# A change to a kernel

A Trainium2 kernel in Tile. Each change is traced through the code before it is run; then its result is given, and at the end why.

## The inputs

From the reference program:

~~~python
D_MODEL = 1024
BATCH = 1
SEQ = 1024
DEPTH = 1
RET_HEADS = 4
RET_HEAD_DIM = 128
RET_WIDTH = RET_HEADS * RET_HEAD_DIM
RET_CHUNK = 128
ROPE_BASE = 10000.0
SGU_GROUPS = 4
SGU_GROUP_DIM = 128
SGU_WIDTH = SGU_GROUPS * SGU_GROUP_DIM
SGU_CHUNK = 128
MIX_WIDTH = RET_WIDTH + SGU_WIDTH
PROJ_WIDTH = 4 * RET_WIDTH + 2 * SGU_WIDTH
D_FF = 2816
CONV_WIDTH = 3
EPS = 1e-6
kernel_name = "hymba_style_retention_sgu_convffn"
_first_inputs = setup_inputs
_narrow_inputs = setup_inputs
_drawn_inputs = setup_inputs
def setup_inputs(seed: int = 0) -> dict:
    key = jax.random.key(seed)
    ks = jax.random.split(key, 16)
    f32 = jnp.float32
    nrm = lambda k, shape, scale: jax.random.normal(k, shape, f32) * scale
    return {
        "x": nrm(ks[0], (BATCH, SEQ, D_MODEL), 1.0),
        "mix_norm_g": 1.0 + nrm(ks[1], (DEPTH, D_MODEL), 0.01),
        "w_in": nrm(ks[2], (DEPTH, D_MODEL, PROJ_WIDTH), D_MODEL ** -0.5),
        "ret_norm_g": 1.0 + nrm(ks[3], (DEPTH, RET_WIDTH), 0.01),
        "sgu_ln_g": 1.0 + nrm(ks[4], (DEPTH, SGU_GROUPS, SGU_GROUP_DIM), 0.01),
        "sgu_ln_b": nrm(ks[5], (DEPTH, SGU_GROUPS, SGU_GROUP_DIM), 0.01),
        "sgu_w_s": nrm(ks[6], (DEPTH, SGU_GROUPS, SGU_CHUNK, SGU_CHUNK), SGU_CHUNK ** -0.5),
        "sgu_b_s": 1.0 + nrm(ks[7], (DEPTH, SGU_GROUPS, SGU_CHUNK), 0.01),
        "w_out": nrm(ks[8], (DEPTH, MIX_WIDTH, D_MODEL), MIX_WIDTH ** -0.5),
        "ffn_norm_g": 1.0 + nrm(ks[9], (DEPTH, D_MODEL), 0.01),
        "w_up": nrm(ks[10], (DEPTH, D_MODEL, 2 * D_FF), D_MODEL ** -0.5),
        "conv_w": nrm(ks[11], (DEPTH, CONV_WIDTH, 2 * D_FF), CONV_WIDTH ** -0.5),
        "conv_b": nrm(ks[12], (DEPTH, 2 * D_FF), 0.01),
        "w_down": nrm(ks[13], (DEPTH, D_FF, D_MODEL), D_FF ** -0.5),
        "final_norm_g": 1.0 + nrm(ks[14], (D_MODEL,), 0.01),
    }
def setup_inputs(seed=0):
    import zlib
    import numpy as np
    out = dict(_first_inputs(seed))
    spreads = {}
    factors = {'mix_norm_g': 5.241,
     'ret_norm_g': 8.0,
     'sgu_ln_g': 8.0,
     'sgu_ln_b': 8.0,
     'sgu_b_s': 8.0,
     'ffn_norm_g': 8.0,
     'conv_b': 8.0,
     'final_norm_g': 5.738}
    for name, (base, spread) in spreads.items():
        noise = np.random.default_rng([zlib.crc32(name.encode()), seed]).standard_normal(out[name].shape)
        drawn = base * np.exp(spread * noise) if base else spread * noise
        out[name] = __import__('jax').numpy.asarray(drawn.astype(out[name].dtype))
    for name, factor in factors.items():
        out[name] = (out[name] * factor).astype(out[name].dtype)
    return out
def setup_inputs(seed=0):
    out = dict(_narrow_inputs(seed))
    wider = {'ret_norm_g': 8.2,
     'sgu_ln_g': 11.4,
     'sgu_ln_b': 10.43,
     'sgu_b_s': 8.06,
     'ffn_norm_g': 5.55,
     'conv_b': 5.52,
     'final_norm_g': 6.42}
    for name, times in wider.items():
        mean = out[name].mean()
        out[name] = (mean + times * (out[name] - mean)).astype(out[name].dtype)
    return out
def setup_inputs(seed=0):
    import zlib
    import numpy as np
    out = dict(_drawn_inputs(seed))
    spreads = {}
    factors = {}
    for name, (base, spread) in spreads.items():
        noise = np.random.default_rng([zlib.crc32(name.encode()), seed]).standard_normal(out[name].shape)
        drawn = base * np.exp(spread * noise) if base else spread * noise
        out[name] = __import__('jax').numpy.asarray(drawn.astype(out[name].dtype))
    for name, factor in factors.items():
        out[name] = (out[name] * factor).astype(out[name].dtype)
    return out
~~~

## The kernel

This version passes the check below.

~~~python
import math
from contextlib import ExitStack
import numpy as np
import concourse.bass as bass
import concourse.tile as tile
from concourse import mybir
from concourse._compat import with_exitstack
F32 = mybir.dt.float32
F32R = mybir.dt.float32r
AF = mybir.ActivationFunctionType
ALU = mybir.AluOpType
P = 128
D = 1024
S = 1024
KT = D // P
NCH = S // P
NH = 4
NG = 4
FF = 2816
FT = FF // P
HALF = 512
EPS = 1e-6
PAIR = (P, 2, HALF)
KH = FT // 2
NB = 4 * KH
def host_constants():
    f = np.float32
    half = P // 2
    inv = np.power(10000.0, -np.arange(half) / half).astype(f)
    ang = (np.arange(S, dtype=f)[:, None] * inv[None, :]).astype(f)
    cos, sin = np.cos(ang).astype(f), np.sin(ang).astype(f)
    cosT = np.concatenate([cos.T, cos.T], 0)
    sinT = np.concatenate([sin.T, -sin.T], 0)
    lg = np.log(f(1.0) - np.power(f(2.0), f(-5.0) - np.arange(NH, dtype=f))).astype(f)
    pos = np.arange(P, dtype=f)
    diff = pos[None, :] - pos[:, None]
    scale = f(P ** -0.5)
    dm = np.where(diff[None] >= 0, np.exp(lg[:, None, None] * np.maximum(diff, f(0))[None]), f(0)).astype(f)
    maskT = (dm * scale).transpose(1, 0, 2)
    kdec = (np.exp(lg[:, None] * (f(P) - f(1) - pos)[None]).astype(f) * scale).T
    qdec = np.exp(lg[:, None] * (pos + f(1))[None]).astype(f)
    cdec = np.exp(lg * f(P)).astype(f)
    tri = (pos[:, None] <= pos[None, :]).astype(f)
    return {
        "mq": np.ascontiguousarray(np.stack([maskT, np.broadcast_to(qdec[None], (P, NH, P))], 2).astype(f)),
        "rope": np.ascontiguousarray(np.stack([cosT, sinT], 1).astype(f)),
        "kdec": np.ascontiguousarray(kdec.astype(f)),
        "tri": tri,
        "ident": np.eye(P, dtype=f),
        "cdec": [float(c) for c in cdec],
    }
HC = host_constants()
VEC = {"g1": (0, 8), "g2": (8, 8), "gf": (16, 8), "gr": (24, 4), "lng": (28, 4), "kdec": (32, 4), "cw": (36, 132), "cb": (168, 44)}
NVEC = 212
@with_exitstack
def decoder_layer(ctx, tc, io, out):
    nc = tc.nc
    cp = ctx.enter_context(tc.tile_pool(name="cp", bufs=1))
    up = ctx.enter_context(tc.tile_pool(name="up", bufs=38))
    hp = ctx.enter_context(tc.tile_pool(name="hp", bufs=4))
    wp = ctx.enter_context(tc.tile_pool(name="wp", bufs=3))
    sp = ctx.enter_context(tc.tile_pool(name="sp", bufs=2))
    pp = ctx.enter_context(tc.tile_pool(name="pp", bufs=4, space=bass.MemoryType.PSUM))
    dp = ctx.enter_context(tc.tile_pool(name="dp", bufs=1, space=bass.MemoryType.DRAM))
    def U(name, dt=F32, shape=(P, 1024)):
        return up.tile(list(shape), dt, tag="u", name=name)
    def H(name, shape=(P, 512)):
        return hp.tile(list(shape), F32, tag="h", name=name)
    def A(name):
        return pp.tile([P, HALF], F32, tag="acc", name=name, bufs=5)
    def M(name, shape=(P, 512)):
        return pp.tile(list(shape), F32, tag="sm", name=name, bufs=3)
    def W(name):
        return wp.tile([P, 8, P], F32, tag="w", name=name, bufs=4)
    vec = cp.tile([P, NVEC], F32, name="vec")
    ident = cp.tile([P, P], F32, name="ident")
    ones = cp.tile([P, P], F32, name="ones")
    tri = cp.tile([P, P], F32, name="tri")
    epst = cp.tile([P, 1], F32, name="epst")
    mhalf = cp.tile([P, 8], F32, name="mhalf")
    rc1 = cp.tile([P, 8], F32, name="rc1")
    def V(key, j=None):
        o, n = VEC[key]
        return vec[:, o:o + n] if j is None else vec[:, o + j:o + j + 1]
    hs = lambda t, h: t[:, h * HALF:(h + 1) * HALF]
    cut = lambda n: slice(n * P, (n + 1) * P)
    def split_w(src, name, tile=None, eng=None):
        n = src.shape[1]
        if tile:
            wh, wl = tile(name + "h"), tile(name + "l")
        else:
            wh = wp.tile([P, 8, P], F32R, tag="wh", name=name + "h")
            wl = wp.tile([P, 8, P], F32R, tag="wl", name=name + "l")
        nc.scalar.activation(wh[:, :n], src, AF.Copy)
        (eng or nc.vector).tensor_tensor(wl[:, :n], src, wh[:, :n].bitcast(F32), ALU.subtract)
        return wh, wl
    def load_w(src, name, n=KT, tile=None):
        w = W(name)
        nc.sync.dma_start(w[:, :n], src)
        return split_w(w[:, :n], name, tile)
    def split(src, name):
        h, l = U(name + "h", F32R, src.shape), U(name + "l", F32R, src.shape)
        nc.scalar.activation(h, src, AF.Copy)
        nc.vector.tensor_tensor(l, src, h.bitcast(F32), ALU.subtract)
        return h, l
    def mm(ps, w, r):
        wh, wl = w
        n = len(r)
        for k in range(n):
            rh, rl = r[k]
            for t, (a, b) in enumerate(((wh, rh), (wh, rl), (wl, rh))):
                a = a[k] if isinstance(a, list) else a[:, k]
                nc.tensor.matmul(ps, a, b, start=(k == 0 and t == 0), stop=(k == n - 1 and t == 2))
    def product(ps, w, r, start):
        wh, wl = w
        n = len(r)
        todo = [(wh, k, b) for k in range(n) for b in r[k]] + [(wl, k, r[k][0]) for k in range(n)]
        for i, (a, k, b) in enumerate(todo):
            nc.tensor.matmul(ps, a[:, k], b, start=(start and i == 0), stop=(i == 3 * n - 1), skip_group_check=not start)
    def UW(name):
        return U(name, F32, (P, 8, P))
    class Unit:
        def __init__(u, ws, R, name, tile=W, kh=4):
            u.wa, u.wb = ws
            u.kh = kh
            u.a = [u.wa[:, o:o + kh] for o in (0, kh)] if not isinstance(u.wa, list) else u.wa
            u.R, u.name, u.tile = R, name, tile
        def sub(u, o, a, b, op=ALU.subtract, eng=None):
            (eng or nc.vector).tensor_tensor(o, a, b, op)
        def prep(u, src, key, eng=None):
            h, l = split_w(src, u.name + key, eng=eng)
            return [(h[:, o:o + u.kh], l[:, o:o + u.kh]) for o in range(0, src.shape[1], u.kh)]
        def prep_a(u, eng=None):
            u.La = u.prep(u.wa, "a", eng)
        def sums_s(u, eng=None):
            k = u.kh
            u.s = s = u.tile(u.name + "s")[:, :2 * k]
            u.sub(s[:, :k], u.wb[:, :k], u.wb[:, k:], ALU.add, eng)
            u.sub(s[:, k:], s[:, :k], u.a[0], eng=eng)
        def split_s(u):
            u.Ls = u.prep(u.s, "b")
        def prep_s(u):
            u.sums_s()
            u.split_s()
        def sums_t(u, eng=None):
            k = u.kh
            u.t = t = u.tile(u.name + "t")[:, :2 * k]
            u.sub(t[:, k:], u.a[1], u.s[:, k:], eng=eng)
            u.sub(t[:, :k], u.a[0], u.wb[:, :k], eng=eng)
        def split_t(u):
            u.Lt = u.prep(u.t, "c")
        def prep_t(u):
            u.sums_t()
            u.split_t()
        def prep_b(u):
            u.Lb = u.prep(u.wb[:, u.kh:], "d")[0]
        def m1(u, bank=A):
            u.X = bank(u.name + "X")
            product(u.X, u.La[0], u.R["R11"], True)
        def n1(u):
            u.s1 = H(u.name + "p1")
            nc.scalar.activation(u.s1, u.X, AF.Copy)
        def m2(u):
            u.Z = A(u.name + "Z")
            product(u.Z, u.La[1], u.R["R21"], True)
        def n2(u):
            u.ra = U(u.name + "ra")
            u.sub(hs(u.ra, 0), u.Z, u.s1, ALU.add)
        def m5(u):
            u.Y = A(u.name + "Y")
            product(u.Y, u.Ls[0], u.R["T1"], True)
        def n5(u):
            u.s5 = H(u.name + "p5")
            nc.scalar.activation(u.s5, u.Y, AF.Copy)
        def m6(u):
            product(u.X, u.Ls[1], u.R["T2"], False)
        def n6(u):
            u.s6 = H(u.name + "p6")
            nc.scalar.activation(u.s6, u.X, AF.Copy)
        def m3(u):
            product(u.Y, u.Lt[1], u.R["R22"], False)
        def n3(u):
            u.sub(hs(u.ra, 1), u.Y, u.s6, ALU.add)
        def m7(u):
            product(u.X, u.Lt[0], u.R["T3"], False)
        def n7(u):
            u.rb = U(u.name + "rb")
            u.sub(hs(u.rb, 1), u.X, u.s5, ALU.add)
        def m4(u):
            product(u.X, u.Lb, u.R["T4"], False)
        def n4(u):
            nc.scalar.activation(hs(u.rb, 0), u.X, AF.Copy)
        def p(u, i, *k):
            getattr(u, f"m{i}")(*k)
            getattr(u, f"n{i}")()
    def load_pair(srcs, name, tile=W):
        ws = [tile(f"{name}w{j}")[:, :src.shape[1]] for j, src in enumerate(srcs)]
        for w, src in zip(ws, srcs):
            nc.sync.dma_start(w, src)
        return ws
    def finish(u):
        u.prep_s()
        u.p(5)
        u.p(6)
        u.prep_t()
        u.p(3)
        u.p(7)
        u.prep_b()
        u.p(4)
        return u.ra, u.rb
    def unit(srcs, R, name):
        u = Unit(load_pair(srcs, name), R, name)
        u.prep_a()
        u.p(1)
        u.p(2)
        return finish(u)
    def block(R, key, parts):
        R[key] = []
        for j, p in enumerate(parts):
            h, l = split(p, f"{key}{j}")
            R[key] += [(h[:, m], l[:, m]) for m in range(p.shape[1])]
    def sub2(eng, o, a, b):
        for j in range(2):
            eng.tensor_tensor(o[j], a[j], b[j], ALU.subtract)
    def both(us, *names):
        for n in names:
            for u in us:
                u.p(n) if isinstance(n, int) else getattr(u, n)()
    wk = [H(f"wk0{j}", (P, 4, P)) for j in range(2)]
    wq, wsv = W("wq0"), W("wsv0")
    wv, wg = UW("wv0"), UW("wg0")
    raw = [[U(f"x{half}{j}", F32, PAIR) for j in range(4)] for half in range(2)]
    r11, r21, r12, r22 = raw[0][:2], raw[0][2:], raw[1][:2], raw[1][2:]
    nc.vector.memset(ones, 1.0)
    nc.vector.memset(epst, EPS)
    nc.vector.memset(mhalf, -0.5)
    with tc.manual_schedule(engines={mybir.EngineType.SP}):
        def ldx(half, j):
            nc.sync.dma_start(raw[half][j], io["xT"][:, 2 * j:2 * j + 2, half * HALF:(half + 1) * HALF])
        nc.sync.dma_start(vec, io["vec"])
        nc.sync.dma_start(wk[0], io["w_in"][:, 4, :4])
        ldx(0, 0)
        ldx(0, 1)
        nc.sync.dma_start(wk[1], io["w_in"][:, 4, 4:])
        nc.sync.dma_start(wv, io["w_in"][:, 8])
        ldx(0, 2)
        ldx(0, 3)
        nc.sync.dma_start(wsv, io["w_in"][:, 20])
        ldx(1, 0)
        ldx(1, 1)
        nc.sync.dma_start(wq, io["w_in"][:, 0])
        ldx(1, 2)
        ldx(1, 3)
        nc.sync.dma_start(wg, io["w_in"][:, 12])
    R = {k: [] for k in ("R11", "R21", "T1", "T2", "R22", "T3", "T4")}
    def hi_lo(key, t, j=None):
        h, l = [U(f"{key}{len(R[key])}{i}", F32R, PAIR) for i in "hl"]
        if j is None:
            nc.scalar.activation(h, t, AF.Copy)
            nc.vector.tensor_tensor(l, t, h.bitcast(F32), ALU.subtract)
        else:
            for m in range(2):
                nc.scalar.activation(h[:, m], t[:, m], AF.Identity, scale=V("g1", 2 * j + m))
            for m in range(2):
                nc.vector.scalar_tensor_tensor(l[:, m], t[:, m], V("g1", 2 * j + m), h[:, m].bitcast(F32), ALU.mult, ALU.subtract)
        R[key] += [(h[:, m], l[:, m]) for m in range(2)]
    def gain(t, j, pool):
        for m in range(2):
            if pool:
                nc.gpsimd.tensor_scalar(t[:, m], t[:, m], V("g1", 2 * j + m), None, ALU.mult)
            else:
                nc.scalar.activation(t[:, m], t[:, m], AF.Identity, scale=V("g1", 2 * j + m))
    a0, b0 = us = [Unit([wk, wq], R, "A0"), Unit([wv, wg], R, "B0", UW)]
    g0 = Unit([wsv, None], R, "G0")
    def split_a(u, j):
        h, l = split_w(u.a[j], f"{u.name}a{j}")
        u.La += [(h, l)]
    def sub(o, a, b):
        nc.vector.tensor_tensor(o, a, b, ALU.subtract)
    xn = []
    ss1 = sp.tile([P, 8], F32, tag="ss", name="ss1")
    def load_xn(a, b):
        for n in range(a, b):
            xn.append(U(f"xn{n}"))
            nc.sync.dma_start(xn[n], io["xN"][:, n])
    def squares(a, b):
        for n in range(a, b):
            nc.scalar.activation(xn[n], xn[n], AF.Square, accum_out=ss1[:, n:n + 1])
    with tc.manual_schedule(engines={mybir.EngineType.PE, mybir.EngineType.DVE, mybir.EngineType.Activation}):
        a0.La = []
        split_a(a0, 0)
        hi_lo("R11", r11[0], 0)
        hi_lo("R11", r11[1], 1)
        for j in range(2):
            gain(r11[j], j, True)
        a0.m1()
        split_a(a0, 1)
        b0.prep_a()
        b0.m1()
        hi_lo("R21", r21[0], 2)
        a0.n1()
        hi_lo("R21", r21[1], 3)
        a0.m2()
        g0.prep_a()
        b0.n1()
        b0.m2()
        gain(r12[0], 0, False)
        nc.vector.tensor_tensor(r11[0], r12[0], r11[0], ALU.subtract)
        a0.n2()
        gain(r12[1], 1, False)
        g0.m1(M)
        nc.vector.tensor_tensor(r11[1], r12[1], r11[1], ALU.subtract)
        hi_lo("T1", r11[0])
        b0.n2()
        a0.sums_s()
        hi_lo("T1", r11[1])
        g0.n1()
        g0.m2()
        a0.split_s()
        gain(r22[0], 2, False)
        a0.m5()
        gain(r22[1], 3, False)
        b0.sums_s()
        g0.n2()
        load_xn(0, 3)
        sub(r11[0], r22[0], r11[0])
        b0.split_s()
        sub(r11[1], r22[1], r11[1])
        a0.n5()
        b0.m5()
        for j in range(2):
            hi_lo("T2", r11[j])
        for j in range(2):
            nc.gpsimd.tensor_tensor(r12[j], r22[j], r12[j], ALU.subtract)
        b0.n5()
        a0.m6()
        hi_lo("R22", r22[0])
        a0.sums_t(nc.gpsimd)
        hi_lo("R22", r22[1])
        b0.m6()
        b0.sums_t(nc.gpsimd)
        a0.split_t()
        b0.split_t()
        for j in range(2):
            gain(r21[j], 2 + j, False)
        sub2(nc.gpsimd, r21, r21, r11)
        a0.n6()
        b0.n6()
        a0.m3()
        b0.m3()
        hi_lo("T3", r12[0])
        hi_lo("T3", r12[1])
        a0.n3()
        a0.m7()
        a0.prep_b()
        b0.n3()
        hi_lo("T4", r21[0])
        b0.m7()
        a0.n7()
        hi_lo("T4", r21[1])
        b0.prep_b()
        a0.m4()
        b0.n7()
        squares(0, 3)
        b0.m4()
        a0.n4()
        b0.n4()
    load_xn(3, NCH)
    rope = [U("cosR"), U("sinR")]
    nc.sync.dma_start(ident, io["ident"])
    for j in range(2):
        nc.sync.dma_start(rope[j], io["rope"][:, j])
    nc.sync.dma_start(tri, io["tri"])
    early = [(u.ra, u.rb) for u in us]
    def rstd_columns(ss, width, name):
        n = ss.shape[1]
        ms = sp.tile([P, 8], F32, tag="ms", name=name + "ms")
        nc.vector.tensor_scalar(ms[:, :n], ss, 1.0 / width, EPS, ALU.mult, ALU.add)
        rc = sp.tile([P, 8], F32, tag="rc", name=name + "rc")
        nc.gpsimd.tensor_tensor(rc[:, :n], ms[:, :n], mhalf[:, :n], ALU.pow)
        return rc
    squares(3, NCH)
    nc.vector.tensor_copy(rc1, rstd_columns(ss1, D, "r1"))
    rb1 = U("rb1")
    dg = U("dg", F32, (P, 8, P))
    nc.vector.tensor_tensor(dg, ident.unsqueeze(1).to_broadcast([P, 8, P]), rc1.unsqueeze(2).to_broadcast([P, 8, P]), ALU.mult)
    for half in range(2):
        ps = M(f"r1bc{half}")
        nc.tensor.matmul(ps, ones, dg[:, half * 4:(half + 1) * 4], start=True, stop=True)
        nc.scalar.activation(hs(rb1, half), ps, AF.Copy)
    for j in range(2):
        nc.vector.tensor_tensor(rope[j], rope[j], rb1, ALU.mult)
    mixd = dp.tile([P, 8, S], F32, name="mixd")
    chunks = lambda t: t.rearrange("p (n c) -> p n c", c=P)
    def rotate(t, b):
        nc.vector.tensor_tensor(b[0:64], t[64:128], rope[1][64:128], ALU.mult)
        nc.vector.tensor_tensor(b[64:128], t[0:64], rope[1][0:64], ALU.mult)
        nc.vector.tensor_tensor(t, t, rope[0], ALU.mult)
        nc.gpsimd.tensor_tensor(t, t, b, ALU.add)
    def small4(name, f, n=4):
        ps = M(name, (P, 4, P))
        for j in range(n):
            f(ps[:, j], j)
        return ps
    def mixed(half):
        cols = slice(half * HALF, (half + 1) * HALF)
        rows = [(0, 2), (4, 6), (2, 3), (6, 7)]
        ld = [U(f"mr{half}{a}", F32, (P, b - a, HALF)) for a, b in rows]
        for t, (a, b) in zip(ld, rows):
            nc.sync.dma_start(t, mixd[:, a:b, cols])
        res = []
        for t, (a, b) in zip(ld, rows):
            hi, lo = split(t, f"mx{half}{a}")
            res += [(hi[:, m], lo[:, m]) for m in range(b - a)]
        return res
    MIX = [0, 1, 4, 5, 2, 6, 3, 7]
    for h in range(NH):
        hc = sp.tile([P, 4, P], F32, tag="hc", name=f"hc{h}")
        nc.sync.dma_start(hc[:, 0:2], io["mq"][:, h])
        kT, qT = early[0] if h == 0 else unit([io["w_in"][:, 4 + h], io["w_in"][:, h]], R, f"A{h}")
        kn, sT = U(f"kn{h}", F32, (P, 8, P)), U(f"sT{h}", F32, (P, 8, P))
        rotate(kT, kn.rearrange("p a b -> p (a b)"))
        rotate(qT, sT.rearrange("p a b -> p (a b)"))
        for half in range(2):
            pk = small4(f"pk{h}{half}", lambda o, j: nc.tensor.transpose(o, kT[:, cut(half * 4 + j)], ident))
            nc.scalar.activation(kn[:, half * 4:half * 4 + 4], pk, AF.Identity, scale=V("kdec", h))
        for half in range(2):
            ps = small4(f"pS{h}{half}", lambda o, j: nc.tensor.matmul(o, kT[:, cut(half * 4 + j)], qT[:, cut(half * 4 + j)], start=True, stop=True))
            nc.vector.tensor_tensor(sT[:, half * 4:half * 4 + 4], ps, hc[:, 0].unsqueeze(1).to_broadcast([P, 4, P]), ALU.mult)
        qd = chunks(qT)
        nc.gpsimd.tensor_tensor(qd, qd, hc[:, 1].unsqueeze(1).to_broadcast([P, 8, P]), ALU.mult)
        vT, sg = early[1] if h == 0 else unit([io["w_in"][:, 8 + h], io["w_in"][:, 12 + h]], R, f"B{h}")
        v = chunks(vT)
        pv = [small4(f"pv{h}{half}", lambda o, j: nc.tensor.transpose(o, vT[:, cut(half * 4 + j)], ident)) for half in range(2)]
        for half in range(2):
            nc.vector.tensor_tensor(v[:, half * 4:half * 4 + 4], pv[half], rc1[:, half * 4:half * 4 + 4].unsqueeze(2).to_broadcast([P, 4, P]), ALU.mult)
        nc.vector.tensor_tensor(sg, sg, rb1, ALU.mult)
        nc.scalar.activation(sg, sg, AF.Silu)
        pkv = [small4(f"pkv{h}{half}", lambda o, j: nc.tensor.matmul(o, kn[:, half * 4 + j], v[:, half * 4 + j], start=True, stop=True), 4 - half) for half in range(2)]
        st = kn
        for n in range(NCH - 1):
            src = pkv[n // 4][:, n % 4]
            if n == 0:
                nc.vector.tensor_copy(st[:, 0], src)
            else:
                nc.vector.scalar_tensor_tensor(st[:, n], st[:, n - 1], HC["cdec"][h], src, ALU.mult, ALU.add)
        ss = sp.tile([P, 8], F32, tag="ss", name=f"oss{h}")
        def attend(n):
            def f(o, j):
                nc.tensor.matmul(o, sT[:, n + j], v[:, n + j], start=True, stop=(n + j == 0))
                if n + j:
                    nc.tensor.matmul(o, qd[:, n + j], st[:, n + j - 1], start=False, stop=True)
            return f
        pos = [small4(f"po{h}{half}", attend(half * 4)) for half in range(2)]
        for half, po in enumerate(pos):
            lo = half * 4
            on = sT[:, lo:lo + 4]
            for j in range(4):
                nc.scalar.activation(on[:, j], po[:, j], AF.Square, accum_out=ss[:, lo + j:lo + j + 1])
            rc = rstd_columns(ss[:, lo:lo + 4], P, f"o{h}{half}")
            nc.vector.tensor_tensor(on, po, rc[:, :4].unsqueeze(2).to_broadcast([P, 4, P]), ALU.mult)
            pt = small4(f"pt{h}{half}", lambda o, j: nc.tensor.transpose(o, on[:, j], ident))
            nc.vector.scalar_tensor_tensor(hs(sg, half), pt.rearrange("p a b -> p (a b)"), V("gr", h), hs(sg, half), ALU.mult, ALU.mult)
        if h < NH - 1:
            nc.sync.dma_start(mixd[:, h], sg)
        g = h
        ws, cb = hc[:, 2], hc[:, 3]
        nc.sync.dma_start(ws, io["wsT"][:, g])
        nc.gpsimd.tensor_tensor(ws, ws, tri, ALU.mult)
        lb = sp.tile([P, P], F32, tag="lb", name=f"lb{g}", bufs=1)
        nc.sync.dma_start(lb, io["lnb"][g].partition_broadcast(P))
        nc.sync.dma_start(cb, io["bs"][g].partition_broadcast(P))
        pc = M(f"pc{g}", (P, P))
        nc.tensor.matmul(pc, lb, ws, start=True, stop=True)
        nc.vector.tensor_tensor(cb, pc, cb, ALU.add)
        if g:
            svT, u = unit([io["w_in"][:, 20 + g], io["w_in"][:, 16 + g]], R, f"G{g}")
        else:
            g0.wb = W("G0w1")
            nc.sync.dma_start(g0.wb, io["w_in"][:, 16])
            svT, u = finish(g0)
        if g == NG - 1:
            mx = [mixed(0), None]
            direct = [split(sg, "mx3")]
        nc.vector.tensor_tensor(u, u, rb1, ALU.mult)
        nc.scalar.activation(u, u, AF.Gelu)
        sv = chunks(svT)
        pt = [small4(f"psv{g}{half}", lambda o, j: nc.tensor.transpose(o, svT[:, cut(half * 4 + j)], ident)) for half in range(2)]
        bst = sp.tile([P, 8, 6], F32, tag="bst", name=f"bst{g}")
        mv = sp.tile([P, 8, 2], F32, tag="mv", name=f"mv{g}")
        for n in range(NCH):
            nc.scalar.activation(sv[:, n], pt[n // 4][:, n % 4], AF.Gelu, scale=rc1[:, n:n + 1])
        for n in range(NCH):
            nc.vector.bn_stats(bst[:, n], sv[:, n])
            nc.vector.bn_aggr(mv[:, n], bst[:, n])
        rv = rstd_columns(mv[:, :, 1], 1.0, f"v{g}")
        for n in range(NCH):
            nc.vector.tensor_scalar(sv[:, n], sv[:, n], mv[:, n, 0:1], rv[:, n:n + 1], ALU.subtract, ALU.mult)
        if g == NG - 1:
            mx[1] = mixed(1)
        pm = [small4(f"pmx{g}{half}", lambda o, j: nc.tensor.matmul(o, sv[:, half * 4 + j], ws, start=True, stop=True)) for half in range(2)]
        for half in range(2):
            m = sv[:, half * 4:half * 4 + 4]
            nc.vector.scalar_tensor_tensor(m, pm[half], V("lng", g), cb.unsqueeze(1).to_broadcast([P, 4, P]), ALU.mult, ALU.add)
            (nc.gpsimd if g < NG - 1 else nc.vector).tensor_tensor(hs(u, half), hs(svT, half), hs(u, half), ALU.mult)
        if g < NG - 1:
            nc.sync.dma_start(mixd[:, 4 + g], u)
    class Norm:
        def __init__(u, parts, name):
            u.parts, u.name, u.n = parts, name, parts[0].shape[1]
        def columns(u):
            nb = u.n // P
            pc = M(u.name + "pc", (P, nb))
            for j in range(nb):
                for i, t in enumerate(u.parts):
                    nc.tensor.matmul(pc[:, j:j + 1], t[:, cut(j)], ones[:, :1], start=(i == 0), stop=(i == len(u.parts) - 1))
            rc = sp.tile([P, 8], F32, tag="rc", name=u.name + "rc")
            nc.scalar.activation(rc[:, :nb], pc, AF.Sqrt, scale=1.0 / D, bias=epst)
            nc.vector.reciprocal(rc[:, :nb], rc[:, :nb])
            u.dg = H(u.name + "dg")[:, :u.n].rearrange("p (a b) -> p a b", b=P)
            nc.vector.tensor_tensor(u.dg, ident.unsqueeze(1).to_broadcast([P, nb, P]), rc[:, :nb].unsqueeze(2).to_broadcast([P, nb, P]), ALU.mult)
        def spread(u):
            u.rs = M(u.name)[:, :u.n]
            nc.tensor.matmul(u.rs, ones, u.dg, start=True, stop=True)
            return u.rs
    x2d = dp.tile([P, 8, S], F32, name="x2d")
    direct.append(split(u, "mx7"))
    for half in range(2):
        mx[half] += [tuple(hs(t, half) for t in d) for d in direct]
    R = {}
    sqs = [H(f"sq{th}") for th in range(2)]
    xr = [{}, {}]
    wo = {}
    KEEP = (0, 1, 4, 5, 6, 7)
    ORDER = [6, 7, 4, 5, 2, 3]
    Ur = lambda name: U(name, F32R, (P, 8, P))
    class Out:
        def __init__(u, th, n):
            u.th, u.n, u.cols = th, n, slice(th * HALF, (th + 1) * HALF)
            u.w = wo.pop(n) if n in wo else load_w(io["w_out"][:, n], f"wo{th}{n}", tile=Ur if th == 0 and n in KEEP[2:] else None)
            if th == 0 and n in KEEP:
                wo[n] = u.w
            if n % 2 == 0:
                t = U(f"xr{th}{n}", F32, PAIR)
                nc.sync.dma_start(t, io["xT"][:, n:n + 2, u.cols])
                xr[th][n // 2] = t
        def product(u):
            u.ps = A(f"po{u.th}{u.n}")
            mm(u.ps, [[t[:, k] for k in MIX] for t in u.w], mx[u.th])
        def residual(u):
            u.y = xr[u.th][u.n // 2][:, u.n % 2]
            nc.vector.tensor_tensor(u.y, u.ps, u.y, ALU.add)
            if u.n % 2:
                nc.sync.dma_start(x2d[:, u.n - 1:u.n + 1, u.cols], xr[u.th][u.n // 2])
        def square(u):
            u.sq = sqs[u.th] if u.n == 0 else H(f"xq{u.th}{u.n}")
            nc.scalar.activation(u.sq, u.y, AF.Square)
        def add(u):
            if u.n:
                nc.vector.tensor_tensor(sqs[u.th], sqs[u.th], u.sq, ALU.add)
        def all(u):
            for f in (u.product, u.residual, u.square, u.add):
                f()
    def prescaled(th):
        return [U(f"nx{th}{j}", F32, PAIR) for j in range(4)]
    def prescale(nx, th, n):
        nc.scalar.activation(nx[n // 2][:, n % 2], xr[th][n // 2][:, n % 2], AF.Identity, scale=V("g2", n))
    def scale(eng, t, rs):
        eng.tensor_tensor(t, t, rs.unsqueeze(1).to_broadcast(list(PAIR)), ALU.mult)
    for th, n in [(0, 0), (0, 1), (1, 0), (1, 1)]:
        Out(th, n).all()
    for n in range(2, 8):
        Out(0, n).all()
    nx0 = prescaled(0)
    for n in range(8):
        prescale(nx0, 0, n)
    with tc.manual_schedule(engines={mybir.EngineType.PE}):
        Out(1, ORDER[0]).all()
        nr = Norm([sqs[0]], "r20")
        nr.columns()
        Out(1, ORDER[1]).all()
        rs = nr.spread()
    for t in nx0:
        scale(nc.vector, t, rs)
    r11, r21 = nx0[:2], nx0[2:]
    block(R, "R11", r11)
    block(R, "R21", r21)
    for n in ORDER[2:3]:
        Out(1, n).all()
    us = u0, u1 = [Unit(load_pair([io["w_up"][:, i], io["w_up"][:, FT + i]], f"u{i}", UW), R, f"u{i}", UW) for i in range(2)]
    for u in us:
        h, l = split(u.wa, u.name + "a")
        u.La = [(h[:, o:o + 4], l[:, o:o + 4]) for o in (0, 4)]
    for n in ORDER[3:]:
        Out(1, n).all()
    nx1 = prescaled(1)
    for n in [0, 1] + ORDER:
        prescale(nx1, 1, n)
    u2 = Unit(load_pair([io["w_up"][:, 2], io["w_up"][:, FT + 2]], "u2"), R, "u2")
    u2.prep_a()
    both(us, "prep_s", "sums_t")
    r12, r22 = nx1[:2], nx1[2:]
    R["T1"] = []
    with tc.manual_schedule(engines={mybir.EngineType.PE, mybir.EngineType.DVE}):
        u0.p(1)
        u0.p(2)
        nr = Norm([sqs[1]], "r21")
        nr.columns()
        u1.p(1)
        rs = nr.spread()
        rsb = H("rsb")
        nc.scalar.activation(rsb, rs, AF.Copy)
        for j in range(2):
            scale(nc.vector, r12[j], rs)
            nc.vector.tensor_tensor(r11[j], r12[j], r11[j], ALU.subtract)
        u1.p(2)
        for j in range(2):
            h, l = split(r11[j], f"T1{j}")
            R["T1"] += [(h[:, m], l[:, m]) for m in range(2)]
        for j in range(2):
            scale(nc.gpsimd, r22[j], rsb)
            nc.vector.tensor_tensor(r11[j], r22[j], r11[j], ALU.subtract)
        u2.p(1, M)
        u2.p(2)
        both(us, 5)
        R["T2"] = []
        for j in range(2):
            h, l = split(r11[j], f"T2{j}")
            R["T2"] += [(h[:, m], l[:, m]) for m in range(2)]
    sub2(nc.gpsimd, r12, r22, r12)
    both(us, 6)
    block(R, "R22", r22)
    both(us, "split_t", 3)
    sub2(nc.gpsimd, r21, r21, r11)
    block(R, "T3", r12)
    both(us, 7)
    block(R, "T4", r21)
    both(us, "prep_b", 4)
    early = [(u.ra, u.rb) for u in us]
    BLK = {k: i for i, k in enumerate(("R11", "R21", "R22", "T1", "T3", "T4", "T2"))}
    gb = dp.tile([P, 7, KH, HALF], F32, name="gb")
    sd = dp.tile([P, 2, NB, P], F32, name="sd")
    halves = lambda t: t.rearrange("p (a b) -> p a b", b=HALF)
    def taps(r, i):
        t = U(f"cv{i}")
        nc.scalar.activation(t, r, AF.Identity, scale=V("cw", 88 + i), bias=V("cb", i))
        nc.vector.scalar_tensor_tensor(t[:, 1:], r[:, :S - 1], V("cw", 44 + i), t[:, 1:], ALU.mult, ALU.add)
        nc.vector.scalar_tensor_tensor(t[:, 2:], r[:, :S - 2], V("cw", i), t[:, 2:], ALU.mult, ALU.add)
        return t
    g = {}
    def conv(ra, rb, i):
        a = taps(ra, i)
        nc.scalar.activation(a, a, AF.Silu)
        b = taps(rb, FT + i)
        (nc.gpsimd if i < 2 else nc.vector).tensor_tensor(a, a, b, ALU.mult)
        g[i] = halves(a)
    def blocks_of(j):
        e, o = g.pop(2 * j), g.pop(2 * j + 1)
        nc.sync.dma_start(gb[:, 0, j], e[:, 0])
        nc.sync.dma_start(gb[:, 1:3, j], o)
        for x, y, z in ((e[:, 0], e[:, 1], e[:, 0]), (e[:, 1], o[:, 1], e[:, 1]), (o[:, 1], o[:, 1], e[:, 0]), (o[:, 0], o[:, 0], o[:, 1])):
            nc.gpsimd.tensor_tensor(x, y, z, ALU.subtract)
        nc.sync.dma_start(gb[:, 3:5, j], e)
        nc.sync.dma_start(gb[:, 5:7, j], o)
    class Up(Unit):
        def __init__(u, i):
            u.i = i
            super().__init__(load_pair([io["w_up"][:, j] for j in (i, FT + i)], f"u{i}"), R, f"u{i}")
            u.prep_a()
    KEY = {1: "R11", 2: "R21", 5: "T1", 6: "T2", 7: "T3", 4: "T4", 3: "R22"}
    SEQ = [2, 1, 5, 6, 7, 4, 3]
    wd = io["w_down"]
    SRC = {1: (wd[:, 0, 0],), 2: (wd[:, 0, 1],), 4: (wd[:, 1, 1],), 5: (wd[:, 1, 0], wd[:, 1, 1]),
           6: (sd[:, 0], wd[:, 0, 0]), 7: (wd[:, 0, 0], wd[:, 1, 0]), 3: (wd[:, 0, 1], sd[:, 1])}
    act = {i: [] for i in SEQ}
    wts = {i: [] for i in SEQ}
    def load_act(i, j):
        n = min(2, KH - 2 * j)
        src = gb[:, BLK[KEY[i]], 2 * j:2 * j + n]
        if n == 2:
            h, l = [U(f"g{i}{j}{x}", F32R, PAIR) for x in "hl"]
        else:
            e = U(f"g{i}{j}e", F32R, PAIR)
            h, l = e[:, :1], e[:, 1:]
        x = l.bitcast(F32)
        nc.sync.dma_start(x, src)
        nc.scalar.activation(h, x, AF.Copy)
        nc.vector.tensor_tensor(l, x, h.bitcast(F32), ALU.subtract)
        act[i] += [(h[:, m], l[:, m]) for m in range(n)]
    def last_act(i, x):
        e = U(f"g{i}e", F32R, PAIR)
        nc.scalar.activation(e[:, 0], x, AF.Copy)
        nc.vector.tensor_tensor(e[:, 1], x, e[:, 0].bitcast(F32), ALU.subtract)
        act[i].append((e[:, 0], e[:, 1]))
    def load_wt(i, t):
        lo, n = 8 * t, min(8, NB - 8 * t)
        raw = []
        for m, src in enumerate(SRC[i]):
            raw.append(W(f"wd{i}{t}{m}")[:, :n])
            nc.sync.dma_start(raw[-1], src[:, lo:lo + n])
        w = raw[0]
        if len(raw) == 2:
            nc.vector.tensor_tensor(w, w, raw[1], ALU.add if i == 5 else ALU.subtract)
            if i in (5, 6):
                nc.sync.dma_start(sd[:, i - 5, lo:lo + n], w)
        big = t % 2 == 0 or i == 3
        h, l = split_w(w, f"wd{i}{t}", tile=(lambda name: U(name, F32R, (P, 8, P))) if big else None)
        wts[i] += [(h[:, m], l[:, m]) for m in range(n)]
    x2 = [None] * 8
    def load_x2(n):
        x2[n] = U(f"x2{n}")
        nc.sync.dma_start(x2[n], x2d[:, n])
    def down(ps, i, p, start, ks, stop, cols=slice(0, HALF)):
        first = start
        todo = [(k, s) for k in ks for s in range(2)] + [(k, 2) for k in ks]
        for n, (k, s) in enumerate(todo):
            w, r = wts[i][p * KH + k], act[i][k]
            nc.tensor.matmul(ps, w[s // 2], r[s % 2][:, cols], start=first, stop=stop and n == len(todo) - 1, skip_group_check=True)
            first = False
    def acc(n, half, ps):
        o = hs(x2[n], half)
        nc.vector.tensor_tensor(o, ps, o, ALU.add)
    PREP = {2: [(load_act, j) for j in range(5)]}
    for i in SEQ[1:]:
        PREP[i] = [f for j in range(6) for f in ((load_act, j), (load_wt, j))]
        if i == 1:
            PREP[i] = [f for f in PREP[i] if f != (load_act, 5)]
    def prep(i, n):
        for f, j in PREP[i][:n]:
            f(i, j)
        PREP[i] = PREP[i][n:]
    def pair(u, ahead):
        u.p(1)
        ahead(1)
        u.p(2)
        u.sums_s()
        u.split_s()
        ahead(2)
        u.p(5)
        ahead(3)
        u.p(6)
        u.sums_t()
        u.split_t()
        ahead(4)
        u.p(3)
        u.prep_b()
        ahead(5)
        u.p(7)
        ahead(6)
        u.p(4)
    for i, (ra, rb) in enumerate(early):
        conv(ra, rb, i)
    blocks_of(0)
    conv(*finish(u2), 2)
    for i in range(3, FT - 1):
        conv(*unit([io["w_up"][:, i], io["w_up"][:, FT + i]], R, f"u{i}"), i)
        if i % 2:
            blocks_of(i // 2)
    last = Up(FT - 1)
    def ahead(j):
        if j in (1, 2, 3, 4, 5):
            prep(2, 1)
        if j == 4:
            load_wt(2, 0)
        if j == 5:
            load_wt(2, 1)
        if j == 6:
            prep(1, 1)
    pair(last, ahead)
    load_wt(2, 2)
    prep(1, 1)
    load_x2(0)
    load_x2(2)
    conv(last.ra, last.rb, FT - 1)
    e, o = g[FT - 2], g[FT - 1]
    last_act(2, o[:, 0])
    for t in range(3, 6):
        load_wt(2, t)
    last1 = U("g1e", F32R, PAIR)
    nc.scalar.activation(last1[:, 0], e[:, 0], AF.Copy)
    nc.vector.tensor_tensor(last1[:, 1], e[:, 0], last1[:, 0].bitcast(F32), ALU.subtract)
    blocks_of(KH - 1)
    X = [None] * 4
    with tc.manual_schedule(engines={mybir.EngineType.PE}):
        Z = [M(f"dZ{p}") for p in range(3)] + [A("dZ3")]
        for p in range(4):
            down(Z[p], 2, p, True, range(KH - 1), False)
            prep(1, 1)
        for p in range(4):
            down(Z[p], 2, p, False, [KH - 1], True)
            if p:
                load_x2(2 * p + 2) if p < 3 else None
            acc(2 * p, 0, Z[p])
        prep(1, 20)
        act[1].append((last1[:, 0], last1[:, 1]))
        for i, nxt in zip(SEQ[1:-1], SEQ[2:]):
            for p in range(4):
                prep(nxt, 3)
                if i in (1, 6, 7, 4):
                    if i == 1:
                        X[p] = A(f"dX{p}")
                        load_x2(2 * p + 1)
                    ps = X[p]
                else:
                    ps = M(f"dY{i}{p}")
                down(ps, i, p, i in (1, 5), range(KH), True)
                for n, half in {1: [(0, 0)], 5: [(0, 1), (1, 1)], 6: [(0, 1)], 7: [(1, 1)], 4: [(1, 0)]}[i]:
                    acc(2 * p + n, half, ps)
    sq = U("sq3")
    class Block:
        def __init__(u, b0, nb):
            u.blk, u.nb, u.key, u.n, u.t = slice(b0, b0 + nb), nb, b0, 0, None
        def square(u, n, add=True):
            u.t = H(f"x3q{u.key}{n}")[:, :u.nb] if u.n else sq[:, u.blk]
            nc.scalar.activation(u.t, x2[n][:, u.blk], AF.Square)
            if add and u.n:
                nc.vector.tensor_tensor(sq[:, u.blk], sq[:, u.blk], u.t, ALU.add)
            u.n += 1
        def norm(u, last=False):
            u.nr = Norm([sq[:, u.blk]] + [u.t] * last, f"r3{u.key}")
            u.nr.columns()
        def store(u, n):
            y = x2[n][:, u.blk]
            nc.vector.scalar_tensor_tensor(y, y, V("gf", n), u.nr.rs, ALU.mult, ALU.mult)
            nc.sync.dma_start(out[:, n, u.blk], y)
    with tc.manual_schedule(engines={mybir.EngineType.PE, mybir.EngineType.DVE, mybir.EngineType.Activation}):
        ba, bb, bc = Block(0, HALF), Block(HALF, 256), Block(HALF + 256, 256)
        todo = [lambda n=n: ba.square(n) for n in range(8)]
        todo += [lambda n=n: bb.square(n) for n in (1, 3, 5, 7)]
        todo += [ba.norm, lambda: ba.nr.spread()]
        todo += [lambda n=n: ba.store(n) for n in range(8)]
        todo += [lambda n=n: bc.square(n) for n in (1, 3, 5, 7)]
        for s, b in enumerate((bb, bc)):
            for p in range(4):
                ps = A(f"dQ{s}{p}")[:, :256]
                down(ps, 3, p, True, range(KH), True, slice(s * 256, s * 256 + 256))
                y = x2[2 * p][:, b.blk]
                nc.vector.tensor_tensor(y, ps, y, ALU.add)
                b.square(2 * p, 4 * s + p < 7)
                if s and p == 1:
                    bb.norm()
                if s and p == 2:
                    bb.nr.spread()
                    for n in range(0, 8):
                        bb.store(n)
                k = 4 * s + p
                for f in todo[len(todo) * k // 7:len(todo) * (k + 1) // 7]:
                    f()
        bc.norm(True)
        bc.nr.spread()
        for n in range(8):
            bc.store(n)
def kernel(**inputs):
    import concourse.bacc as bacc
    from concourse.bass_utils import run_bass_kernel_spmd
    a = {k: np.asarray(v) for k, v in inputs.items()}
    c = np.ascontiguousarray
    def cols(w, kt):
        j = w.shape[1] // P
        return c(w.reshape(kt, P, j, P).transpose(1, 2, 0, 3))
    def per_part(v):
        return v.reshape(-1, P).T
    x = a["x"][0]
    vec = np.concatenate([
        per_part(a["mix_norm_g"][0]), per_part(a["ffn_norm_g"][0]), per_part(a["final_norm_g"]),
        per_part(a["ret_norm_g"][0]), per_part(a["sgu_ln_g"][0]), HC["kdec"],
        per_part(a["conv_w"][0]), per_part(a["conv_b"][0])], axis=1)
    arrays = {
        "xT": c(x.T.reshape(KT, P, S).transpose(1, 0, 2)),
        "xN": c(x.reshape(NCH, P, D).transpose(1, 0, 2)),
        "w_in": cols(a["w_in"][0], KT),
        "w_out": cols(a["w_out"][0], KT),
        "w_up": cols(a["w_up"][0], KT),
        "w_down": c(cols(a["w_down"][0], FT).reshape(P, 4, 2, FT // 2, 2, P).transpose(0, 2, 4, 1, 3, 5).reshape(P, 2, 2, NB, P)),
        "vec": c(vec),
        "wsT": c(a["sgu_w_s"][0].transpose(2, 0, 1)),
        "lnb": c(a["sgu_ln_b"][0]),
        "bs": c(a["sgu_b_s"][0]),
        **{k: HC[k] for k in ("rope", "mq", "tri", "ident")},
    }
    nc = bacc.Bacc("TRN2", target_bir_lowering=False, num_devices=1)
    io = {k: nc.dram_tensor(f"in_{k}", v.shape, F32, kind="ExternalInput").ap() for k, v in arrays.items()}
    out = nc.dram_tensor("out_0", (P, KT, S), F32, kind="ExternalOutput").ap()
    with tile.TileContext(nc, schedule_with_timeline_sim=True) as tc:
        decoder_layer(tc, io, out)
    r = run_bass_kernel_spmd(nc, [{f"in_{k}": v for k, v in arrays.items()}], core_ids=[0])
    o = r.results[0]["out_0"]
    return c(o.transpose(2, 1, 0).reshape(1, S, D))
~~~

## The check

Each version is built for the chip and then run in the instruction-level simulator with its race detector on. The run must end, and the outputs must be finite and agree with the reference within bounds. A version can fail by a data race, a semaphore race, a deadlock, NaN or inf, wrong values, a read of memory that it has not written, or a refusal by the build. The simulator fills memory that was never written with NaN and refuses most reads of bytes that still belong to an earlier tile. Tile gives a tile its slot at its first write; tiles of one tag take their slots in the order in which the code first writes them, while other ready work may be reordered; a deadlock over slots is found when the kernel is built. The race detector takes semaphore waits and drains, with what follows from them, as order. Queue order serves between TensorE's matmuls and transposes, except in the row-tile case below; on another engine it does not order a compute instruction's write after an earlier compute instruction's read, whatever the distance. It also counts as data races, when nothing orders them, two engines on one PSUM bank and 32-partition quadrant, reads included; two matmuls from different row tiles of one tiling mode into one bank and quadrant; and two Pool instructions in which different Q7 cores both read or both write the same 16 partitions, the cores being counted from each operand's start partition. A wait on an engine's compute instruction covers its earlier compute instructions. Most reads of SBUF or PSUM bytes last written under another tensor's name are refused, padding included.

## Change 1, to the kernel above

~~~diff
--- before.py
+++ after.py
@@ -639,7 +639,6 @@
     early = [(u.ra, u.rb) for u in us]
     BLK = {k: i for i, k in enumerate(("R11", "R21", "R22", "T1", "T3", "T4", "T2"))}
     gb = dp.tile([P, 7, KH, HALF], F32, name="gb")
-    sd = dp.tile([P, 2, NB, P], F32, name="sd")
     halves = lambda t: t.rearrange("p (a b) -> p a b", b=HALF)
     def taps(r, i):
         t = U(f"cv{i}")
@@ -668,10 +667,11 @@
             super().__init__(load_pair([io["w_up"][:, j] for j in (i, FT + i)], f"u{i}"), R, f"u{i}")
             u.prep_a()
     KEY = {1: "R11", 2: "R21", 5: "T1", 6: "T2", 7: "T3", 4: "T4", 3: "R22"}
-    SEQ = [2, 1, 5, 6, 7, 4, 3]
+    SEQ = [2, 1, 5, 6, 3, 7, 4]
     wd = io["w_down"]
-    SRC = {1: (wd[:, 0, 0],), 2: (wd[:, 0, 1],), 4: (wd[:, 1, 1],), 5: (wd[:, 1, 0], wd[:, 1, 1]),
-           6: (sd[:, 0], wd[:, 0, 0]), 7: (wd[:, 0, 0], wd[:, 1, 0]), 3: (wd[:, 0, 1], sd[:, 1])}
+    a1, a2, b1, b2 = [wd[:, i, j] for i in range(2) for j in range(2)]
+    SRC = {1: [a1], 2: [a2], 4: [b2], 5: [b1, b2], 6: [a1], 3: [a2], 7: [a1, b1]}
+    sums = {}
     act = {i: [] for i in SEQ}
     wts = {i: [] for i in SEQ}
     def load_act(i, j):
@@ -699,12 +699,16 @@
             raw.append(W(f"wd{i}{t}{m}")[:, :n])
             nc.sync.dma_start(raw[-1], src[:, lo:lo + n])
         w = raw[0]
-        if len(raw) == 2:
-            nc.vector.tensor_tensor(w, w, raw[1], ALU.add if i == 5 else ALU.subtract)
-            if i in (5, 6):
-                nc.sync.dma_start(sd[:, i - 5, lo:lo + n], w)
-        big = t % 2 == 0 or i == 3
-        h, l = split_w(w, f"wd{i}{t}", tile=(lambda name: U(name, F32R, (P, 8, P))) if big else None)
+        if i == 5:
+            sums[t] = U(f"ds{t}", F32, (P, 8, P))
+        if i in (5, 6, 3):
+            s = sums[t][:, :n]
+            x, y, op = {5: (w, raw[-1], ALU.add), 6: (s, w, ALU.subtract), 3: (w, s, ALU.subtract)}[i]
+            nc.vector.tensor_tensor(s, x, y, op)
+            w = s
+        elif i == 7:
+            nc.vector.tensor_tensor(w, w, raw[1], ALU.subtract)
+        h, l = split_w(w, f"wd{i}{t}", tile=(lambda name: U(name, F32R, (P, 8, P))) if i == SEQ[-1] else None)
         wts[i] += [(h[:, m], l[:, m]) for m in range(n)]
     x2 = [None] * 8
     def load_x2(n):
@@ -796,15 +800,15 @@
         for i, nxt in zip(SEQ[1:-1], SEQ[2:]):
             for p in range(4):
                 prep(nxt, 3)
-                if i in (1, 6, 7, 4):
+                if i in (1, 6, 7):
                     if i == 1:
                         X[p] = A(f"dX{p}")
                         load_x2(2 * p + 1)
                     ps = X[p]
                 else:
                     ps = M(f"dY{i}{p}")
-                down(ps, i, p, i in (1, 5), range(KH), True)
-                for n, half in {1: [(0, 0)], 5: [(0, 1), (1, 1)], 6: [(0, 1)], 7: [(1, 1)], 4: [(1, 0)]}[i]:
+                down(ps, i, p, i in (1, 5, 3), range(KH), True)
+                for n, half in {1: [(0, 0)], 5: [(0, 1), (1, 1)], 6: [(0, 1)], 3: [(0, 1)], 7: [(1, 1)]}[i]:
                     acc(2 * p + n, half, ps)
     sq = U("sq3")
     class Block:
@@ -824,28 +828,25 @@
             nc.vector.scalar_tensor_tensor(y, y, V("gf", n), u.nr.rs, ALU.mult, ALU.mult)
             nc.sync.dma_start(out[:, n, u.blk], y)
     with tc.manual_schedule(engines={mybir.EngineType.PE, mybir.EngineType.DVE, mybir.EngineType.Activation}):
-        ba, bb, bc = Block(0, HALF), Block(HALF, 256), Block(HALF + 256, 256)
-        todo = [lambda n=n: ba.square(n) for n in range(8)]
-        todo += [lambda n=n: bb.square(n) for n in (1, 3, 5, 7)]
-        todo += [ba.norm, lambda: ba.nr.spread()]
-        todo += [lambda n=n: ba.store(n) for n in range(8)]
-        todo += [lambda n=n: bc.square(n) for n in (1, 3, 5, 7)]
-        for s, b in enumerate((bb, bc)):
-            for p in range(4):
-                ps = A(f"dQ{s}{p}")[:, :256]
-                down(ps, 3, p, True, range(KH), True, slice(s * 256, s * 256 + 256))
-                y = x2[2 * p][:, b.blk]
-                nc.vector.tensor_tensor(y, ps, y, ALU.add)
-                b.square(2 * p, 4 * s + p < 7)
-                if s and p == 1:
-                    bb.norm()
-                if s and p == 2:
-                    bb.nr.spread()
-                    for n in range(0, 8):
-                        bb.store(n)
-                k = 4 * s + p
-                for f in todo[len(todo) * k // 7:len(todo) * (k + 1) // 7]:
-                    f()
+        ba, bb, bc = Block(HALF, HALF), Block(0, 256), Block(256, 256)
+        def squares(b, ns):
+            return [lambda n=n: b.square(n) for n in ns]
+        def stores(b, ns):
+            return [lambda n=n: b.store(n) for n in ns]
+        even = range(0, 8, 2)
+        todo = [squares(ba, range(4)) + squares(bb, even), squares(ba, range(4, 8)) + squares(bc, even),
+                [ba.norm], [lambda: ba.nr.spread()] + stores(ba, range(2)), stores(ba, range(2, 6)),
+                [bb.norm] + stores(ba, range(6, 8)), [lambda: bb.nr.spread()] + stores(bb, range(8)), []]
+        for k in range(8):
+            s, p = divmod(k, 4)
+            b = (bb, bc)[s]
+            ps = X[p][:, b.blk]
+            down(ps, 4, p, False, range(KH), True, b.blk)
+            y = x2[2 * p + 1][:, b.blk]
+            nc.vector.tensor_tensor(y, ps, y, ALU.add)
+            b.square(2 * p + 1, k < 7)
+            for f in todo[k]:
+                f()
         bc.norm(True)
         bc.nr.spread()
         for n in range(8):
~~~

### Trace

1. The diff, hunk by hunk.
 - Hunk 1 drops `sd`, the DRAM tensor of weight sums.
 - Hunk 2 makes `SEQ` `[2, 1, 5, 6, 3, 7, 4]`, gives `SRC` single sources for 6 and 3, and adds the dict `sums`.
 - Hunk 3 (`load_wt`) keeps the sums in six `U` tiles `ds0..ds5` (tag `u`, 38 slots). The split uses `U` tiles only when `i == SEQ[-1]`; before it did so for `t % 2 == 0 or i == 3`. Every other split goes to tags `wh` and `wl` of pool `wp`.
 - Hunk 4 drops 4 from the products that go to `X[p]` in the loop. Product 3 goes to an `M` bank with start True and `acc` on (0, 1).
 - Hunk 5 makes the tail run product 4 into `X[p][:, b.blk]` by column halves. Blocks are now ba = 512..1023, bb = 0..255, bc = 256..511, with a new `todo` list. It touches `x2`, `sq`, the `h` slots and the `sm` banks.

2. Sums. For i = 5, `s = w + raw[-1]` is b1 + b2. For i = 6, `s = s - w` is S1 - a1. For i = 3, `s = w - s` is a2 - S2. These match the old `(sd[:, 0], wd[:, 0, 0])` and `(wd[:, 0, 1], sd[:, 1])`. Each `ds{t}` is first written at i = 5 over `[:, :n]`, with n = 8 for t = 0..4 and n = 4 for t = 5 (NB = 44), and is read only over `[:, :n]`. For i = 7, `w - raw[1]` is a1 - b1. Does the in-place update at i = 6 overwrite data that the split of i = 5 still reads? The split reads `s` as `src` earlier in the trace, and Tile orders the write after that read. The arithmetic closes.

3. Product order. `X[p]` collects 1, 6, 7 and then 4. C12 collects 5, P1+P6 and 3. Half 1 of the odd `x2` gets 5 and P1+P6+P7. Half 0 of the odd `x2` gets P1+P6+P7+P4 in the tail. Product 3 only adds to (0, 1), so moving it before 7 changes no sum. Values close.

4. Tail accumulation. Does `start=False` on `X[p][:, 0:256]` find the written bits set? Product 1 wrote all 512 columns of `X[p]` with start True. By the Trainium skill's page on PSUM, a matmul without `first_mm` adds where the bit is set, and VectorE reads do not change the bits. Five `acc` slots hold `dZ3` and four `X`, and no further `A` tile is requested. This closes.

5. Tail squares.
 - k = 0 runs `bb.square(1)`, with `sq[:, 0:256]` as target because `u.n` is 0. Then come ba 0..3 and bb 0, 2, 4, 6.
 - k = 1 runs bb 3, ba 4..7 and the bc evens.
 - k = 3 finishes bb with its eighth square, and `bb.norm` runs at k = 5.
 - k = 7 is `bc.square(7, False)`, whose `u.t` goes to `norm(True)`.
 - `sm` banks are requested as ba pc, ba rs, bb pc, bb rs, bc pc, bc rs. Three slots suffice: ba rs ends with `store(7)` at k = 5, before bc pc is requested.
 - At most three `h` tiles overlap near each `dg`, and there are four.
 This closes.

6. Slots of `wh` and `wl`. `wh = wp.tile([P, 8, P], F32R, tag="wh", ...)` names no `bufs`, so it takes the pool's `bufs=3`, and `wl` likewise. Which tiles take them around product 2? In trace order:
 - `ahead(4)`: `load_wt(2, 0)`.
 - `ahead(5)`: `load_wt(2, 1)`.
 - `ahead(6)`: `prep(1, 1)`, which is `load_act(1, 0)`.
 - after `pair`: `load_wt(2, 2)`, then `prep(1, 1)`, which is `load_wt(1, 0)`.
 - then `for t in range(3, 6): load_wt(2, t)`.
 Before the change, even t went to `U`. Tag `wh` then saw only (2,1), (2,3), (2,5), exactly three. Now `SEQ[-1]` is 4, so it sees seven in this order: (2,0), (2,1), (2,2), (1,0), (2,3), (2,4), (2,5).

7. When is each one released? `down` reads `wts[i][p * KH + k]` with KH = 11. Piece t holds indices 8t..8t+7. The PE order is fixed by `tc.manual_schedule(engines={mybir.EngineType.PE})`.
 - First loop, k = 0..9: p = 0 reads 0..9 (t 0, 1), p = 1 reads 11..20 (t 1, 2), p = 2 reads 22..31 (t 2, 3), p = 3 reads 33..42 (t 4, 5).
 - Second loop, k = 10: p = 0 reads 10 (t = 1), p = 1 reads 21 (t = 2), p = 2 reads 32 (t = 4), p = 3 reads 43 (t = 5).
 So (2,0) is free after first-loop p = 0. (2,1) lives until second-loop p = 0, and (2,2) until second-loop p = 1.

8. Run by hand. Slots hold (2,0), (2,1), (2,2). First-loop p = 0 runs on t 0 and 1, and the slot of (2,0) frees. The next first write of the tag is (1,0), which takes it. (1,0) holds indices 0..7 of product 1, read at i = 1, p = 0, after both loops of product 2. The next request is (2,3). Its possible donors are (2,1), (2,2) and (1,0), and all three are released only by matmuls of the second loop or later. First-loop p = 1 runs. First-loop p = 2 reads index 24, in (2,3), which has no slot, so PE stops there. The second loop is behind it in the fixed PE order.

9. Can (2,3) overtake (1,0)? Tiles of one tag are first written in code order, so it cannot. Even if it could, first-loop p = 3 needs t 4 and 5 while t 1 and 2 wait for the second loop, four live tiles on three slots. Is another home available? The `tile=` argument is None for i = 2 and i = 1, so `split_w` takes its else branch. The ring closes: the write of (2,3) waits for a release, the release waits for second-loop matmuls, and those follow the matmul that reads (2,3).

10. Tag `u` in the new tail. During i = 7, `act[7]` (11), `act[4]` (11), `x2` (8) and `wts[4]` (12) make 42 against 38. The later splits wait only until product 7 ends, and product 7 reads none of `wts[4]`. By itself this adds a wait and no cycle.

11. Weighing. The sums, PSUM accumulation, block order and norm banks trace correctly. The certain fault is the loss of the `U` slots for even pieces. Seven tiles queue on three `wh` slots while PE order keeps (2,1), (2,2) and (1,0) alive past the first use of (2,3). Slots are assigned while the kernel is built, so the forecast is a deadlock over slots found there, before any value is computed.

Verdict before the run: it deadlocks (chance of passing: 3 in 100).

### Result

The version deadlocked.

~~~text
DeadlockException: Deadlock detected!
Tile wd23h_6349 (needed by I-6351, InstActivation from kernel.py::94) is waiting for a slot of tag 'wh' of pool 'wp' (bufs=3); all of that tag's slots are held by wd10h_6326, wd21h_6282, wd22h_6320.
Tile wd120_6518 (needed by I-6519, InstDMACopy from kernel.py::700) is waiting for a slot of tag 'w' of pool 'wp' (bufs=4); all of that tag's slots are held by wd110_6447, wd230_6347, wd240_6353, wd250_6359.
If the tiles on a line above must be live at the same time, raise bufs= for their tag or give some of them another tag.
  line 885, in kernel: with tile.TileContext(nc, schedule_with_timeline_sim=True) as tc:
~~~

## Trying a fix

Steps 6 to 9 found it: wd23h waits on tag wh (bufs=3), held by wd21h, wd22h and wd10h, which are (2,1), (2,2) and (1,0). The "w" line, wd120, is downstream. The repair must restore U homes for even pieces of products 2 and 1.

~~~diff
--- before.py
+++ after.py
@@ -709,5 +709,6 @@
         elif i == 7:
             nc.vector.tensor_tensor(w, w, raw[1], ALU.subtract)
-        h, l = split_w(w, f"wd{i}{t}", tile=(lambda name: U(name, F32R, (P, 8, P))) if i == SEQ[-1] else None)
+        big = i == SEQ[-1] or (i in SEQ[:2] and t % 2 == 0)
+        h, l = split_w(w, f"wd{i}{t}", tile=(lambda name: U(name, F32R, (P, 8, P))) if big else None)
         wts[i] += [(h[:, m], l[:, m]) for m in range(n)]
     x2 = [None] * 8
~~~

Tag wh then sees only (2,1), (2,3), (2,5) during product 2, and (1,0) leaves that queue. Products 5, 6, 3 and 7 run p by p, with at most three pieces live. Tag u peaks at 38 around product 2, and at 11 + 11 + 8 + 6 = 36 with the sums; the last weights may wait for product 7 to end. The tail, never yet run, is the remaining risk. Chance of passing: 85 in 100.

The patched version passed the check.

The run confirms that the deadlock is gone; nothing was run on a chip. The patch cures the fault for the check, giving up `wh` homes for products 2 and 1's even pieces. Restoring product 2's alone would do by the count, so "must" is too strong. "sees only" misses the `prep_b` tile and (1,1), which takes (2,3)'s slot. With "the sums", the demand at product 1 is 11 + 11 + 8 + 6 + 6 = 42, since its own even pieces take 6 more, so some of these tiles wait.

## Why change 1 failed

The rule is that a slot is freed only after the last use of its tile, so a ring closes when every slot of the tag is held by a tile whose last use stands, in the fixed PE order, behind the matmul that needs the waiting tile. It comes from the Tile page's release per tile, which depends on all accessors, from the check's text on slots and from `tc.manual_schedule`. Before the change, `t % 2 == 0` sent even pieces to `U`, so pieces 1 and 2 of product 2 did not share one tag with piece 0 of product 1.

On a chip. The build stops while the instructions are being ordered, so no program exists and nothing reaches a chip.

The trace in hindsight. The forecast was right, by the real cause. Steps 6 to 8 decided it, and the holders named in step 8 are those in the message. Step 6 is false in "it sees seven in this order": `prep_b` runs between `ahead(4)` and `ahead(5)` and splits a `wh` tile between (2,0) and (2,1), so there are eight up to (2,5). That tile is freed after product `m4` and leaves the holders unchanged; (1,1) and (1,2) follow in the first loop, behind (2,3), and do not change them either. The same omission makes false step 6's "saw only (2,1), (2,3), (2,5), exactly three", since the `prep_b` tile came before (2,1) there too and (1,1) followed (2,5) in the first loop, and step 11's "Seven tiles". Step 10 called the 42 tiles in tag `u` a wait and no cycle; the patched version keeps that demand and passed, which bears it out. The message agrees with step 9 that (2,3) does not overtake (1,0). It does not test the arithmetic and tail of steps 2 to 5, but the patched version keeps those lines and passed.

To carry over. When a change puts more tiles on a tag, list that tag's first writes in code order and each tile's last reader in the fixed PE order. Check that the slot each new tile needs is freed before the matmul that reads it, counting prefetched tiles of the next product.
